# A change to a kernel

A Trainium2 kernel in Tile. Each change is traced through the code before it is run; then its result is given, and at the end why.

## The inputs

From the reference program:

~~~python
D_MODEL = 1024
BATCH = 1
SEQ = 1024
DEPTH = 2
DEC_BATCH = 1
DEC_SEQ = 512
PAST_LEN = 128
N_EVEN = (DEPTH + 1) // 2
N_ODD = DEPTH // 2
BLOCK = 128
ROPE_THETA = 10000.0
EPS = 1e-6
HEAD_DIM = 64
CONV_CH = D_MODEL // 2
CONV_WIDTH = 31
SWA_HEADS = (D_MODEL // 2) // HEAD_DIM
SWA_KV_HEADS = 2
WINDOW = 128
DIFF_HEADS = (D_MODEL // 2) // (2 * HEAD_DIM)
DIFF_WIDTH = DIFF_HEADS * 2 * HEAD_DIM
SSM_INNER = D_MODEL // 2
SSM_HEAD_DIM = 64
SSM_HEADS = SSM_INNER // SSM_HEAD_DIM
SSM_GROUPS = 2
SSM_STATE = 128
SSM_CONV = 5
SSM_CHUNK = 128
SSM_CONV_DIM = SSM_INNER + 2 * SSM_GROUPS * SSM_STATE
EVEN_SPLITS = (2 * CONV_CH, CONV_CH, SWA_HEADS * HEAD_DIM, SWA_KV_HEADS * HEAD_DIM,
               SWA_KV_HEADS * HEAD_DIM, SWA_HEADS * HEAD_DIM)
ODD_SPLITS = (DIFF_WIDTH, DIFF_WIDTH, DIFF_WIDTH, DIFF_WIDTH,
              SSM_INNER, SSM_CONV_DIM, SSM_HEADS, SSM_HEADS)
IN_EVEN = sum(EVEN_SPLITS)
IN_ODD = sum(ODD_SPLITS)
F32 = jnp.float32
~~~

The reference program's inputs, by name, type and shape:

~~~text
x_prompt: float32 [1, 1024, 1024]
x_sample: float32 [1, 512, 1024]
norm_g: float32 [2, 1024]
w_in0: float32 [1, 1024, 2816]
conv_w: float32 [1, 31, 512]
conv_b: float32 [1, 512]
conv_ln_g: float32 [1, 512]
conv_ln_b: float32 [1, 512]
sink: float32 [1, 8]
w_out0: float32 [1, 1024, 1024]
w_in1: float32 [1, 1024, 3600]
lambda_q1: float32 [1, 64]
lambda_k1: float32 [1, 64]
lambda_q2: float32 [1, 64]
lambda_k2: float32 [1, 64]
diff_norm_g: float32 [1, 128]
ssm_conv_w: float32 [1, 5, 1024]
ssm_conv_b: float32 [1, 1024]
dt_bias_f: float32 [1, 8]
dt_bias_b: float32 [1, 8]
a_log_f: float32 [1, 8]
a_log_b: float32 [1, 8]
d_skip: float32 [1, 8]
ssm_norm_g: float32 [1, 512]
w_out1: float32 [1, 1024, 1024]
final_norm_g: float32 [1024]
~~~

## The kernel

This version passes the check below. Parts that the changes do not touch are left out, as marked.

~~~python
import math
from contextlib import ExitStack
import numpy as np
import concourse.bass as bass
import concourse.tile as tile
from concourse import mybir
from concourse._compat import with_exitstack
F32 = mybir.dt.float32
F32R = mybir.dt.float32r
AF = mybir.ActivationFunctionType
ALU = mybir.AluOpType
AX = mybir.AxisListType
PSUM = bass.MemoryType.PSUM
DRAM = bass.MemoryType.DRAM
P = 128
DM = 1024
KT = DM // P
CH = 512
# ... lines 19 to 21 left out
PC_G0, PC_G1, PC_GF, PC_CB, PC_LG, PC_LB = 0, 8, 16, 24, 28, 32
PC_CW = 36
PC_SB = PC_CW + 124
PC_SW = PC_SB + 8
PC_DG = PC_SW + 40
PC_SG = PC_DG + 1
PC_DTB = PC_SG + 4
PC_AL = PC_DTB + 1
NPRM = PC_AL + 1
# ... lines 31 to 42 stand in the diff
@with_exitstack
def trunk_kernel(ctx, tc, x_p, x_s, w0, w1, wdt, wo0, wo1, prm_d, row_d, cos_d, sin_d, cst_d, dlt_d, y_p, y_s):
    nc = tc.nc
    V, S, G, T_ = nc.vector, nc.scalar, nc.gpsimd, nc.tensor
    dma = nc.sync.dma_start
    def pool(name, bufs, **kw):
        return ctx.enter_context(tc.tile_pool(name=name, bufs=bufs, **kw))
    cp = pool("cp", 1)
    wp = pool("wp", 3)
    tp = pool("tp", 2)
    xp = pool("xp", 6)
    dp = pool("dp", 1, space=DRAM)
    pp = pool("pp", 1, space=PSUM)
    cnt = [0]
# ... lines 57 to 63 stand in the diff
        st = ExitStack()
        if name is not None:
            ph["sb"], ph["ps"] = PHASES[name]
            kw = {} if not ph.get("on") else {"reuse_waits": "tile"}
            ph["on"] = True
            ph["sbp"] = st.enter_context(tc.tile_pool(name="s" + name, bufs=1, **kw))
            ph["psp"] = st.enter_context(tc.tile_pool(name="p" + name, bufs=1, space=PSUM, **kw))
        ph["stack"] = st
    def sb(tag, shape, dt=F32):
        if tag in SHARED:
# ... lines 74 to 85 stand in the diff
    def x16():
        return xp.tile([P, KT, CH], F32R, tag="x16", name=nm("x16"))
    def tiny(n, tag, bufs=3):
        return tp.tile([P, n], F32, tag=tag, name=nm(tag), bufs=bufs)
    def const(shape, name, src=None, dt=F32):
        t = cp.tile(list(shape), dt, tag=name, name=name)
        if src is not None:
            dma(out=t, in_=src)
        return t
    def dram(shape, name, dt=F32):
        return dp.tile(list(shape), dt, tag=name, name=name)
    PAIR = (P, 2, CH)
    QUAD = (P, 4, P)
    HEADS = (P, 8, 64)
    prm = const([P, NPRM], "prm", prm_d)
# ... lines 101 to 109 left out
    def xin(g):
        s, c = CHUNKS[g]
        return SQ[s][0].rearrange("(k p) t -> p k t", p=P)[:, :, c * CH:(c + 1) * CH]
    def yout(g):
        s, c = CHUNKS[g]
        return SQ[s][1].rearrange("(k p) t -> p k t", p=P)[:, :, c * CH:(c + 1) * CH]
    def pos(g):
        c = CHUNKS[g][1]
        return slice(c * CH, (c + 1) * CH)
    def tok(g):
        return slice(g * CH, (g + 1) * CH)
    TT = 3 * CH
    NBT = TT // P
    R = NBT * 8
    x1d = dram([P, KT, TT], "x1d")
    x2d = dram([P, KT, TT], "x2d")
    catd = [dram([P, KT, TT], f"cat{i}d") for i in range(2)]
    qd = [dram([4, P, TT], f"q{i}d") for i in range(2)]
    kd = [dram([1 if i == 0 else 4, P, TT], f"k{i}d") for i in range(2)]
    vd = [dram([1 if i == 0 else 4, P, NBT, P], f"v{i}d") for i in range(2)]
# ... lines 130 to 136 stand in the diff
    def rstd_of(ssq, n, scale):
        v = tiny(12, "v")
        V.tensor_scalar(out=v[:, 0:n], in0=ssq, scalar1=scale, scalar2=EPS, op0=ALU.mult, op1=ALU.add)
        r = tiny(12, "r")
        G.tensor_tensor(out=r[:, 0:n], in0=v[:, 0:n], in1=mhalf[:, 0:n], op=ALU.pow)
        return r
    def tok_sum(slabs, n=4):
        acc = pm("ms", (P, 12))[:, 0:n]
        for t in range(n):
            for i, sl in enumerate(slabs):
# ... lines 147 to 163 stand in the diff
                                   in1=bc, op0=ALU.mult, op1=ALU.mult)
    def wide(tag="y6"):
        return sb(tag, (P, 3, CH)) if tag == "y6" else sb("a", (P, 3, CH + 30))[:, :, 0:CH]
    def norm_first(g):
        x, acc = [], None
        for k, n in ((0, 3), (3, 3), (6, 2)):
            t = wide()[:, 0:n, :]
            dma(out=t, in_=xin(g)[:, k:k + n, :])
            sq = wide("a")[:, 0:n, :]
            S.activation(out=sq, in_=t, func=AF.Square)
            if acc is None:
                acc = sq
            else:
                V.tensor_tensor(out=acc[:, 0:n, :], in0=acc[:, 0:n, :], in1=sq, op=ALU.add)
            x += [(t, k, n)]
        V.tensor_tensor(out=acc[:, 0, :], in0=acc[:, 0, :], in1=acc[:, 2, :], op=ALU.add)
        bc = tok_bcast(rstd_of(tok_sum([acc[:, 0, :], acc[:, 1, :]]), 4, 1.0 / DM))
        xh, xl = x16(), x16()
        for t, k, n in x:
            scaled(t, PC_G0, k, bc, n)
            split_into(t, xh[:, k:k + n, :], xl[:, k:k + n, :], G if k == 3 else V)
        return xh, xl
    HK = KT // 2
    def load_w(src, n=P):
        r = []
        for i in range(2):
            raw = sb("wr", (P, HK, P))[:, :, 0:n]
            wh, wl = (wp.tile([P, HK, P], F32R, tag=tg, name=nm(tg))[:, :, 0:n] for tg in ("wh", "wl"))
            dma(out=raw, in_=src[:, HK * i:HK * i + HK, :])
            S.activation(out=wh, in_=raw, func=AF.Copy)
            G.tensor_tensor(out=wl, in0=raw, in1=wh.bitcast(F32), op=ALU.subtract)
            r.append((wh, wl))
        return r
    def proj(w, x, m=P):
        xh, xl = x
        acc = pm("pj")[0:m, :]
        for k in range(KT):
            wh, wl = w[k // HK]
            kk = k % HK
            T_.matmul(acc, wh[:, kk, :], xh[:, k, :], start=(k == 0), stop=False)
            T_.matmul(acc, wh[:, kk, :], xl[:, k, :], start=False, stop=False)
            T_.matmul(acc, wl[:, kk, :], xh[:, k, :], start=False, stop=(k == KT - 1))
        return acc
    phase("A1")
# ... lines 208 to 210 left out
    def load_cs():
        for n, src in (("cos", cos_d), ("sin", sin_d)):
            cs_[n] = sb("cs", (P, 1024))
            dma(out=cs_[n], in_=src)
    load_cs()
    cr = const([P, 3, P], "cr", dt=F32R)
    ngt = sb("fir", (P, 2, P))
    dma(out=ngt, in_=cst_d[:, 5:7, :])
    V.tensor_copy(out=cr[:, 0, :], in_=ident)
    V.tensor_copy(out=cr[:, 1:3, :], in_=ngt)
# ... lines 221 to 223 left out
    V.tensor_scalar(out=cwh[:, :, 0:31], in0=prm[:, PC_CW:PC_CW + 124].rearrange("p (j t) -> p j t", j=4), scalar1=0.5,
                    scalar2=None, op0=ALU.mult)
    cws = const([P, 4, 16], "cws")
    V.tensor_tensor(out=cws, in0=cwh[:, :, 0::2], in1=cwh[:, :, 1::2], op=ALU.add)
    cb2 = const([P, 4], "cb2")
    V.tensor_scalar(out=cb2, in0=prm[:, PC_CB:PC_CB + 4], scalar1=2.0, scalar2=None, op0=ALU.mult)
    dgs = const([P, 1], "dgs")
    V.tensor_scalar(out=dgs, in0=prm[:, PC_DG:PC_DG + 1], scalar1=1.0 - LAM_INIT, scalar2=None, op0=ALU.mult)
    nsink = const([P, 8], "nsink")
    V.tensor_scalar(out=nsink, in0=rows[:, RW_SINK:RW_SINK + 8], scalar1=-1.0, scalar2=None, op0=ALU.mult)
    acoef = const([40, 1], "acoef")
    S.activation(out=acoef, in_=prm[0:40, PC_AL:PC_AL + 1], func=AF.Exp)
    V.tensor_scalar(out=acoef, in0=acoef, scalar1=-1.0, scalar2=None, op0=ALU.mult)
    lt0 = sb("fir", (P, 2, 2, 64))
    dma(out=lt0.rearrange("p a b d -> p (a b d)"), in_=row_d[0, RW_LAM:RW_LAM + 256].partition_broadcast(P))
    lpr = sb("fir", (P, 2, 64))
    V.tensor_tensor(out=lpr, in0=lt0[:, :, 0, :], in1=lt0[:, :, 1, :], op=ALU.mult)
    ls = const([P, 2], "ls")
    V.tensor_reduce(out=ls, in_=lpr, axis=AX.X, op=ALU.add)
    S.activation(out=ls, in_=ls, func=AF.Exp)
# ... lines 244 to 252 stand in the diff
            dma(out=t, in_=dlt_d)
            V.tensor_copy(out=r, in_=t[:, 0:512].rearrange("p (a b) -> p a b", a=4))
            V.tensor_copy(out=l, in_=t[:, 512:768].rearrange("p (a b) -> p a b", a=2))
            rk.append(r)
            lk.append(l)
    xn += [norm_first(1), norm_first(2)]
    def gate(acc, dst):
        t = sb("e2", (P, CH))
        S.activation(out=t, in_=acc, func=AF.Silu)
        dma(out=dst, in_=t)
    def gate2(acc, dst):
        t = sb("e2", (P, CH))
        S.activation(out=t, in_=acc, func=AF.Tanh, scale=0.5)
        V.scalar_tensor_tensor(out=t, in0=t, scalar=1.0, in1=acc, op0=ALU.add, op1=ALU.mult)
        dma(out=dst, in_=t)
    def rope(acc, scale, g, dst):
        cs = pos(g)
        r, rs = sb("e2", (P, CH)), sb("e2", (P, CH))
        S.activation(out=r, in_=acc, func=AF.Copy, scale=scale)
# ... lines 272 to 274 left out
        V.tensor_tensor(out=r, in0=r, in1=cs_["cos"][:, cs], op=ALU.mult)
        G.tensor_tensor(out=rs, in0=rs, in1=cs_["sin"][:, cs], op=ALU.mult)
        V.tensor_tensor(out=r, in0=r, in1=rs, op=ALU.add)
        dma(out=dst[:, tok(g)], in_=r)
    def to_tok(src, n=4):
        pt = pm("tr", (P, n, P))
        for t in range(n):
            T_.transpose(pt[:, t, :], src[:, t * P:(t + 1) * P], ident)
        return pt
    def vproj(acc, g, dst):
        vt = sb("e2", (P, CH))
        S.activation(out=vt, in_=acc, func=AF.Copy)
        pt = to_tok(vt)
        vo = sb("e2", QUAD)
        S.activation(out=vo, in_=pt, func=AF.Copy)
        dma(out=dst[:, 4 * g:4 * g + 4, :], in_=vo)
# ... lines 291 to 293 left out
    def padded(pad):
        a = sb("a", (P, 3, CH + 2 * pad))
        for g, o in ((0, 0), (1, pad + CH), (2, 0), (2, pad + CH)):
            V.memset(a[:, g, o:o + pad], 0.0)
        return a
    def halo(a, pad):
        V.tensor_copy(out=a[:, 0, pad + CH:2 * pad + CH], in_=a[:, 1, pad:2 * pad])
        V.tensor_copy(out=a[:, 1, 0:pad], in_=a[:, 0, CH:CH + pad])
    cv, cvs = [], {}
    def glu_units(j):
        st_ = {}
# ... lines 305 to 313 left out
        return st_, [lambda g=g: one(g) for g in range(3)]
    def conv_units(j, st_):
        def begin():
            a = st_["a"]
            halo(a, 15)
            xs = sb("xs", (P, 3, 271))
            V.tensor_tensor(out=xs, in0=a[:, :, 0::2], in1=a[:, :, 1::2], op=ALU.add)
            st_["xs"] = xs
            f = [sb("fir", (P, 3, n)) for n in (256, 257, 256)]
            st_["f"] = f
            V.tensor_scalar(out=f[0], in0=a[:, :, 1:512:2], scalar1=cwh[:, j, 0:1],
                            scalar2=prm[:, PC_CB + j:PC_CB + j + 1], op0=ALU.mult, op1=ALU.add)
            V.tensor_scalar(out=f[1], in0=a[:, :, 0:513:2], scalar1=cwh[:, j, 1:2], scalar2=None, op0=ALU.mult)
            V.tensor_scalar(out=f[2], in0=xs[:, :, 0:256], scalar1=cws[:, j, 0:1], scalar2=cb2[:, j:j + 1],
                            op0=ALU.mult, op1=ALU.add)
        def taps(s0, s1):
            a, xs, f = st_["a"], st_["xs"], st_["f"]
            for t in range(s0, s1):
                V.scalar_tensor_tensor(out=f[0], in0=a[:, :, 2 * t + 1:2 * t + 512:2], scalar=cwh[:, j, 2 * t:2 * t + 1],
                                       in1=f[0], op0=ALU.mult, op1=ALU.add)
                if t < 15:
                    V.scalar_tensor_tensor(out=f[1], in0=a[:, :, 2 * t:2 * t + 513:2],
                                           scalar=cwh[:, j, 2 * t + 1:2 * t + 2], in1=f[1], op0=ALU.mult, op1=ALU.add)
                V.scalar_tensor_tensor(out=f[2], in0=xs[:, :, t:t + 256], scalar=cws[:, j, t:t + 1],
                                       in1=f[2], op0=ALU.mult, op1=ALU.add)
        def end():
            f = st_["f"]
            y = sb("y6", (P, 3, CH))
            V.tensor_tensor(out=y[:, :, 1::2], in0=f[0], in1=f[1][:, :, 1:257], op=ALU.add)
            V.tensor_tensor(out=f[0], in0=f[0], in1=f[1][:, :, 0:256], op=ALU.add)
            V.tensor_tensor(out=y[:, :, 0::2], in0=f[2], in1=f[0], op=ALU.subtract)
            cv.append(y)
            if j == 1:
                cvs["s"] = wide()
            if j:
                V.tensor_tensor(out=cvs["s"], in0=cv[0] if j == 1 else cvs["s"], in1=y, op=ALU.add)
        return [begin] + [lambda i=i: taps(i, i + 3) for i in range(1, 16, 3)] + [end]
    def spread(r):
        o = wide()
        for g in range(3):
            bc = pm("ms", (P, CH))
            for t in range(4):
                T_.matmul(bc[:, t * P:(t + 1) * P], r[:, 4 * g + t:4 * g + t + 1].to_broadcast([P, P]), ident,
                          start=True, stop=True)
            S.activation(out=o[:, g, :], in_=bc, func=AF.Copy)
        return o
    def conv_ln():
# ... lines 361 to 363 left out
        V.tensor_scalar(out=mu, in0=tok_sum([flat(sm)], 12), scalar1=1.0 / 512, scalar2=None, op0=ALU.mult)
        bc = spread(mu)
        for j in range(4):
            V.tensor_tensor(out=cv[j], in0=cv[j], in1=bc, op=ALU.subtract)
            sq = sm if j == 0 else wide("a")
            S.activation(out=sq, in_=cv[j], func=AF.Square)
            if j:
                V.tensor_tensor(out=sm, in0=sm, in1=sq, op=ALU.add)
        bc = spread(rstd_of(tok_sum([flat(sm)], 12), 12, 1.0 / 512))
        for j in range(4):
            gt = wide("a")
            dma(out=gt, in_=gd[0][:, j, :].rearrange("p (g t) -> p g t", g=3))
            V.tensor_tensor(out=cv[j], in0=cv[j], in1=bc, op=ALU.mult)
            S.activation(out=cv[j], in_=cv[j], func=AF.Silu, scale=prm[:, PC_LG + j:PC_LG + j + 1],
# ... lines 378 to 405 stand in the diff
        t0, T = g0 * CH, ncs * CH
# ... lines 407 to 418 stand in the diff
            q = load_q(CH, lambda d, t: dma(out=d.rearrange("p (j t) -> p j t", j=4),
                                            in_=qd[0][:, 64 * t:64 * t + 64, tq].rearrange("j p t -> p j t")))
            q = q.rearrange("p g (j t) -> p g j t", j=4)
            nmx = tiny(8, "nmx")
            oacc = pm("ms", QUAD)
            for g in range(2):
                hr = slice(64 * g, 64 * g + 64)
                hs = slice(4 * g, 4 * g + 4)
                den = tiny(4, "den")
                prs = []
# ... lines 429 to 435 stand in the diff
                        T_.matmul(o[:, (nk - 1) * P:nk * P], ident_r, neg_hi, start=False, stop=True)
                    mx = nmx[:, 4 * g + j:4 * g + j + 1]
                    V.tensor_reduce(out=mx, in_=o, axis=AX.X, op=ALU.max, negate=True)
                    V.tensor_tensor(out=mx, in0=mx, in1=nsink[:, 4 * g + j:4 * g + j + 1], op=ALU.min)
                    pr = sb("pr", (P, 384))[:, 0:nk * P]
                    S.activation(out=pr, in_=o, func=AF.Exp, bias=mx, accum_out=den[:, j:j + 1])
                    prs.append(pr)
                es = tiny(4, "es")
                V.tensor_tensor(out=es, in0=nmx[:, hs], in1=rows[:, RW_SINK + 4 * g:RW_SINK + 4 * g + 4], op=ALU.add)
                S.activation(out=es, in_=es, func=AF.Exp)
                V.tensor_tensor(out=den, in0=den, in1=es, op=ALU.add)
                V.reciprocal(out=den, in_=den)
                for j in range(4):
                    G.tensor_scalar(out=prs[j], in0=prs[j], scalar1=den[:, j:j + 1], scalar2=1.0, op0=ALU.mult,
                                    op1=ALU.mult)
                for kb in range(nk):
                    pt = pm("tr", QUAD)
                    for j in range(4):
                        T_.transpose(pt[:, j, :], prs[j][:, kb * P:(kb + 1) * P], ident)
                    pT = sb("pT", QUAD)
                    if kb % 2 == 0:
                        S.activation(out=pT, in_=pt, func=AF.Copy)
                    else:
                        V.tensor_copy(out=pT, in_=pt)
                    T_.matmul(oacc[hr], vtok[:, k0 + kb, hr], pT, start=(kb == 0), stop=(kb == nk - 1))
            ot = sb("m2", QUAD)
# ... lines 462 to 483 stand in the diff
            V.tensor_tensor(out=rt, in0=proj(w, st_["c"]), in1=rt, op=ALU.add)
            dma(out=spill[:, j, tok(g)], in_=rt)
            if j == 0:
                S.activation(out=st_["ss"], in_=rt, func=AF.Square)
            else:
# ... lines 489 to 507 stand in the diff
    def xbc(j):
        w = load_w(w1[j])
        a = padded(2)
        for g in GO:
            S.activation(out=a[:, g, 2:2 + CH], in_=proj(w, xn[g]), func=AF.Copy)
        halo(a, 2)
        acc = sb("y6", (P, 3, CH))
        wc = PC_SW + 5 * j
        V.tensor_scalar(out=acc, in0=a[:, :, 0:CH], scalar1=prm[:, wc:wc + 1],
                        scalar2=prm[:, PC_SB + j:PC_SB + j + 1], op0=ALU.mult, op1=ALU.add)
        for t in range(1, 5):
            V.scalar_tensor_tensor(out=acc, in0=a[:, :, t:t + CH],
                                   scalar=prm[:, wc + t:wc + t + 1], in1=acc, op0=ALU.mult, op1=ALU.add)
        S.activation(out=acc, in_=acc, func=AF.Silu)
        if j >= 4:
            dma(out=bcd[:, j - 4, :], in_=acc.rearrange("p g t -> p (g t)"))
        if j < 6:
            for g in range(3):
                pt = to_tok(acc[:, g, :])
                vo = sb("m2", QUAD)
                S.activation(out=vo, in_=pt, func=AF.Copy)
# ... lines 529 to 532 left out
    def dtproj():
        wd = load_w(wdt, 40)
        xb, e, u = (sb("a", (P, 3, CH))[0:40] for _ in range(3))
        for g in GO:
            V.tensor_scalar(out=xb[:, g, :], in0=proj(wd, xn[g], 40), scalar1=prm[0:40, PC_DTB:PC_DTB + 1], scalar2=None,
                            op0=ALU.add)
        V.scalar_tensor_tensor(out=e, in0=xb, scalar=-1.0, in1=xb, op0=ALU.mult, op1=ALU.max)
        S.activation(out=e, in_=e, func=AF.Exp, scale=-1.0)
        V.tensor_scalar(out=u, in0=e, scalar1=1.0, scalar2=None, op0=ALU.add)
        V.scalar_tensor_tensor(out=e, in0=u, scalar=-1.0, in1=e, op0=ALU.add, op1=ALU.subtract)
        S.activation(out=u, in_=u, func=AF.Ln)
        V.tensor_tensor(out=u, in0=u, in1=e, op=ALU.subtract)
        V.scalar_tensor_tensor(out=u, in0=xb, scalar=0.0, in1=u, op0=ALU.max, op1=ALU.add)
        V.tensor_scalar(out=e, in0=u, scalar1=acoef, scalar2=None, op0=ALU.mult)
        for g in range(3):
            for src, dst in ((u, d_t), (e, a_t)):
                pt = pm("tr", (P, 4, 40))
                for t in range(4):
                    T_.transpose(pt[:, t, :], src[:, g, t * P:(t + 1) * P], ident[0:40, 0:40])
                for f in range(2):
                    V.tensor_copy(out=dst[:, f, 4 * g:4 * g + 4, :], in_=pt[:, :, 32 * f:32 * f + 8])
        for f, mats in enumerate(((m_le, m_gt, ones), (m_ge, m_lt, ones))):
            pd = pm("tr", (P, 3, NBT, 8))
            for i, m in enumerate(mats):
                T_.matmul(pd[:, i], m, a_t[:, f], start=True, stop=True)
            S.activation(out=ed[:, f], in_=pd, func=AF.Exp)
        V.tensor_tensor(out=ed[:, :, 1], in0=ed[:, :, 1], in1=d_t, op=ALU.mult)
        for f in range(2):
            pc = pm("tr", (P, 2, P))[0:R]
            T_.matmul(pc[:, 0, :], a_t[:, f], m_le if f == 0 else m_ge, start=True, stop=True)
            T_.transpose(pc[:, 1, :], d_t[:, f].rearrange("p b h -> p (b h)"), ident)
            ac = sb("m2", (P, 2, P))[0:R]
            V.tensor_copy(out=ac[:, 0, :], in_=pc[:, 0, :])
            V.tensor_scalar(out=ac[:, 1, :], in0=pc[:, 1, :], scalar1=1e-37, scalar2=None, op0=ALU.max)
            S.activation(out=ac[:, 1, :], in_=ac[:, 1, :], func=AF.Ln)
            V.tensor_tensor(out=ac[:, 1, :], in0=ac[:, 1, :], in1=ac[:, 0, :], op=ALU.subtract)
            pr = sb("a", (P, 2, 3, P), F32R)[0:R]
            for i in range(3):
                V.tensor_copy(out=pr[:, :, i, :], in_=ac)
                if i < 2:
                    V.tensor_tensor(out=ac, in0=ac, in1=pr[:, :, i, :].bitcast(F32), op=ALU.subtract)
            prf = pr.bitcast(F32)
            for i in range(3):
                dma(out=acd[f, i], in_=prf[:, 0, i, :])
                dma(out=nld[f, :, 4 * i:4 * i + 4, :], in_=prf[:, 1, i, :])
    def bch(a):
        return a.unsqueeze(2).to_broadcast([P, 8, 64])
    def ssd_units(s):
        _, _, g0, ncs = SQ[s]
        b0, NB = g0 * 4, ncs * 4
        st_ = {"prev": None}
        def load_x(b):
            t = sb("x3", (P, 768))
            dma(out=t, in_=xbd[:, b0 + b, :])
            return t
        def state(xb, b, f):
            xd = sb("xd", HEADS)
            G.tensor_tensor(out=xd, in0=xb[:, 0:512].rearrange("p (h d) -> p h d", h=8), in1=bch(ed[:, f, 1, b0 + b, :]),
                            op=ALU.mult)
            acc = pm("ms", HEADS)
            for g in range(2):
                T_.matmul(acc[:, 4 * g:4 * g + 4, :], xb[:, 512 + P * g:512 + P * g + P], xd[:, 4 * g:4 * g + 4, :],
                          start=True, stop=True)
            nx = sb("nx", HEADS)
            if st_["prev"] is None:
                V.tensor_copy(out=nx, in_=acc)
            else:
                V.tensor_tensor(out=nx, in0=st_["prev"], in1=bch(ed[:, f, 2, b0 + b, :]), op=ALU.mult)
                V.tensor_tensor(out=nx, in0=nx, in1=acc, op=ALU.add)
            st_["prev"] = nx
        def back(b):
            if b == NB - 1:
                st_["prev"] = None
            state(load_x(b), b, 1)
            dma(out=pvd[:, b0 + b - 1, :], in_=st_["prev"].rearrange("p h d -> p (h d)"))
        def main(b):
            if b == 0:
                st_["prev"] = None
            xb = load_x(b)
            bc = sb("bc", QUAD)
            dma(out=bc, in_=bcd[:, :, (b0 + b) * P:(b0 + b + 1) * P])
# ... lines 614 to 629 stand in the diff
                S.activation(out=e, in_=sg, func=AF.Exp)
                es.append(e)
            V.tensor_tensor(out=es[0], in0=es[0], in1=es[1], op=ALU.add)
            cb = pm("tr", (P, 2, P))
            for g in range(2):
                T_.matmul(cb[:, g, :], bc[:, g, :], bc[:, 2 + g, :], start=True, stop=True)
            mv = es[0].rearrange("p (g h) l -> p g h l", g=2)
            V.tensor_tensor(out=mv, in0=mv, in1=cb.unsqueeze(2).to_broadcast([P, 2, 4, P]), op=ALU.mult)
            y = sb("y", HEADS)
            G.tensor_tensor(out=y, in0=x8, in1=bch(rows[:, RW_DS:RW_DS + 8]), op=ALU.mult)
            yd = pm("ms", HEADS)
            for h in range(8):
                T_.matmul(yd[:, h, :], es[0][:, h, :], x8[:, h, :], start=True, stop=True)
            V.tensor_tensor(out=y, in0=y, in1=yd, op=ALU.add)
            prevs = [st_["prev"], None]
            if b < NB - 1:
                pb = sb("pb", HEADS)
                dma(out=pb, in_=pvd[:, b0 + b, :].rearrange("p (h d) -> p h d", h=8))
                prevs[1] = pb
            for f in range(2):
                if prevs[f] is None:
                    continue
                yo = pm("ms", HEADS)
                for g in range(2):
                    T_.matmul(yo[:, 4 * g:4 * g + 4, :], bc[:, 2 + g, :], prevs[f][:, 4 * g:4 * g + 4, :],
                              start=True, stop=True)
                t = sb("t", HEADS)
                V.tensor_tensor(out=t, in0=yo, in1=bch(ed[:, f, 0, b0 + b, :]), op=ALU.mult)
                V.tensor_tensor(out=y, in0=y, in1=t, op=ALU.add)
# ... lines 659 to 698 stand in the diff
                st_["o"] = sb("m2", (P, CH))
            q = st_["q"]
            qs = slice((b % 4) * P, (b % 4 + 1) * P)
            nmx, den = tiny(2, "nmx2"), tiny(2, "den2")
            prs = []
            for t in range(2):
                hr = slice(64 * t, 64 * t + 64)
                sct = pm("sc", PAIR)[:, 0:ncs, :]
# ... lines 707 to 713 stand in the diff
                prs.append(pr)
            V.reciprocal(out=den, in_=den)
            V.tensor_tensor(out=den[:, 1:2], in0=den[:, 1:2], in1=nlam, op=ALU.mult)
            G.tensor_scalar(out=prs[1], in0=prs[1], scalar1=den[:, 1:2], scalar2=1.0, op0=ALU.mult, op1=ALU.mult)
            V.scalar_tensor_tensor(out=prs[0], in0=prs[0], scalar=den[:, 0:1], in1=prs[1], op0=ALU.mult, op1=ALU.add)
            oacc = pm("ms", (P, P))
            for kc in range(ncs):
                pt = to_tok(prs[0][:, kc, :])
                pT = sb("pT", QUAD)
                if kc == 0:
                    S.activation(out=pT, in_=pt, func=AF.Copy)
                else:
                    V.tensor_copy(out=pT, in_=pt)
                for i in range(4):
                    kt = 4 * kc + i
                    T_.matmul(oacc, vtok[:, kt, :], pT[:, i, :], start=(kt == 0), stop=(kt == NB - 1))
            S.activation(out=st_["o"][:, qs], in_=oacc, func=AF.Copy)
            if b % 4 == 3:
                o = st_["o"]
                g = g0 + b // 4
                sq = sb("m2", (P, CH))
                S.activation(out=sq, in_=o, func=AF.Square)
                bc = tok_bcast(rstd_of(tok_sum([sq]), 4, 1.0 / P))
                V.scalar_tensor_tensor(out=o, in0=o, scalar=dgs, in1=bc, op0=ALU.mult, op1=ALU.mult)
                dma(out=catd[1][:, h, tok(g)], in_=o)
        return [start] + [lambda b=b: block(b) for b in (range(NB) if cs is None else range(4 * cs, 4 * cs + 4))]
    def merge(a, f):
        na, nf, j = len(a), len(f), 0
        for i, u in enumerate(a):
            u()
            while j < nf and (j + 1) * na <= (i + 1) * nf:
                f[j]()
                j += 1
        for u in f[j:]:
            u()
    def tile_units(i, w, fn, order=(2, 0, 1)):
        st_ = {}
        def one(g):
            if g == order[0]:
                st_["w"] = load_w(w[i])
            fn(proj(st_["w"], xn[g]), g)
        return [lambda g=g: one(g) for g in order]
    N3 = (0, 1, 2)
    def kqv0(i):
        if i == 0:
            return tile_units(8, w0, lambda acc, g: rope(acc, 1.0, g, kd[0][0]), N3)
        if i == 1:
            return tile_units(9, w0, lambda acc, g: vproj(acc, g, vd[0][0]), N3)
        return tile_units(8 + i, w0, lambda acc, g: rope(acc, 0.125, g, qd[0][i - 2]), N3)
    def ag(j):
        return tile_units(18 + j, w0, lambda acc, g: gate(acc, gd[0][:, j, tok(g)]), N3)
    def bg(j):
        return tile_units(14 + j, w0, lambda acc, g: gate2(acc, gd[1][:, j, tok(g)]), N3)
    def run(us):
        for u in us:
            u()
    gl = [glu_units(j) for j in range(4)]
    cu = [conv_units(j, gl[j][0]) for j in range(4)]
    run(gl[0][1])
    merge(gl[1][1] + ag(0), cu[0])
    merge(gl[2][1] + ag(1), cu[1])
    merge(gl[3][1] + ag(2), cu[2])
    merge(ag(3) + kqv0(2) + kqv0(3), cu[3])
    conv_ln()
    run(kqv0(0) + kqv0(1) + kqv0(4) + kqv0(5))
    phase("A2")
    res0 = lambda g, j: xin(g)[:, j, :]
    so = [out_units(wo0, lambda g=g: cat_load(catd[0], gd[1], 4, g), res0, x1d, g) for g in range(3)]
    uS, uP = swa_units(1), swa_units(0)
    merge(uS + uP[:3], bg(0) + bg(1) + bg(2) + bg(3))
    merge(uP[3:6], so[2][1])
    out_norm(so[2][0], x1d, 2, PC_G1, False)
# ... lines 786 to 793 stand in the diff
        xbc(j)
    def kqv1(h):
        return (tile_units(8 + 3 * h, w1, lambda acc, g: rope(acc, 1.0, g, kd[1][h]))
# ... lines 797 to 824 stand in the diff
    n = len(cols) // 128
    a = np.asarray(w)[:, cols].reshape(8, 128, n, 128)
    return np.ascontiguousarray(a.transpose(2, 1, 0, 3))
def _cols(v):
    return np.asarray(v).reshape(-1, 128).T
def _rope_tables():
    inv = (np.float32(1.0) / np.power(np.float32(10000.0), np.arange(0, 64, 2, dtype=np.float32) / np.float32(64)))
    f = np.arange(1024, dtype=np.float32)[:, None] * inv.astype(np.float32)[None, :]
    c, s = np.cos(f.astype(np.float64)).T, np.sin(f.astype(np.float64)).T
# ... lines 834 to 836 left out
def _consts():
# ... lines 838 to 842 left out
    m.append(np.where(c < r, big, np.float32(0)))
    m.append(np.where(c > r, big, np.float32(0)))
# ... lines 845 to 852 left out
def kernel(**inputs):
# ... lines 854 to 872 left out
    wo1 = inp["w_out1"][0]
    prm = np.zeros((128, NPRM), np.float32)
    prm[:, PC_G0:PC_G0 + 8] = _cols(inp["norm_g"][0])
# ... lines 876 to 908 left out
    args = [nc.dram_tensor(k, v.shape, mybir.dt.from_np(v.dtype), kind="ExternalInput").ap() for k, v in arrays.items()]
    for k, n in (("out_p", 1024), ("out_s", 512)):
        args.append(nc.dram_tensor(k, (1024, n), F32, kind="ExternalOutput").ap())
# ... lines 912 to 915 left out
~~~

## The check

Each version is built for the chip and then run in the instruction-level simulator with its race detector on. The run must end, and the outputs must be finite and agree with the reference within bounds. A version can fail by a data race, a semaphore race, a deadlock, NaN or inf, wrong values, a read of memory that it has not written, or a refusal by the build. The simulator fills memory that was never written with NaN and refuses most reads of bytes that still belong to an earlier tile. Tile gives a tile its slot at its first write; tiles of one tag take their slots in the order in which the code first writes them, while other ready work may be reordered; a deadlock over slots is found when the kernel is built.

## Change 1, to the kernel above

~~~diff
--- before.py
+++ after.py
@@ -31,12 +31,12 @@
 RW_SINK, RW_DS, RW_LAM = 0, 8, 16
 NROW = 16 + 256
 PHASES = {
-    "A1": (dict(cs=2, a=2, xs=1, fir=3, y6=6), dict(px=4)),
-    "A2": (dict(k4=3, v4=1, q4=2, raw=2, pr=8, m2=3, pT=3, ss=1, ct=3), dict(s1=3, t2=1)),
-    "B1a": (dict(ct=5, ss=1, m2=4, a=3, y6=2), dict(px=4)),
-    "B1b": (dict(rk=2, lk=2, cs=2, p4=3, x3=2, bc=2, rt=2, xd=2, y=2, t=2, nx=2, pb=2, yc=2), dict(sg=1, px=2)),
-    "B2": (dict(k4=3, v4=1, q4=2, raw=2, pr=4, m2=3, pT=3, ss=1, ct=2), dict(sc=2)),
-    "O1": (dict(m2=4, ct=6, ss=1), dict(px=4)),
+    "A1": (dict(cs=2, a=2, xs=1, fir=3, y6=6), dict(pjx=4)),
+    "A2": (dict(k4=3, v2=1, v4=1, q6=2, raw=2, pr=8, m2=3, pT=3, ss=1, ct=3), dict(s1=3, trx=1)),
+    "B1a": (dict(ct=5, ss=1, m2=4, a=3, y6=2), dict(pjx=4)),
+    "B1b": (dict(rk=4, lk=4, cs=2, p4=4, x3=2, bc=2, rt=1, xd=2, y=2, t=1, nx=4, pb=1, yc=1, zt=1), dict(sg=1, msx=2)),
+    "B2": (dict(k4=4, v2=1, v4=1, q6=2, raw=2, pr=4, m2=2, pT=2, ss=1, ct=2), dict(sc=2)),
+    "O1": (dict(m2=4, ct=8, ss=1), dict(pjx=4)),
 }
 SHARED = dict(wr=3, e2=4, bcs=1)
 BANKS = dict(pj=2, tr=1, ms=1)
@@ -57,7 +57,7 @@
     def nm(s):
         cnt[0] += 1
         return f"{s}_{cnt[0]}"
-    ph = {"n": 0, "t": 0}
+    ph = {}
     def phase(name):
         if "stack" in ph:
             ph["stack"].close()
@@ -74,12 +74,11 @@
             return wp.tile(list(shape), dt, tag=tag, name=nm(tag), bufs=SHARED[tag])
         return ph["sbp"].tile(list(shape), dt, tag=tag, name=nm(tag), bufs=ph["sb"][tag])
     def pm(tag, shape=(P, CH)):
-        if tag == "pj" and "px" in ph["ps"]:
-            n = ph["n"] = (ph["n"] + 1) % (BANKS["pj"] + ph["ps"]["px"])
-            tag = "pj" if n < BANKS["pj"] else "px"
-        if tag == "tr" and "t2" in ph["ps"]:
-            ph["t"] ^= 1
-            tag = ("tr", "t2")[ph["t"]]
+        extra = ph["ps"].get(tag + "x", 0)
+        if extra:
+            n = ph[tag] = (ph.get(tag, -1) + 1) % (BANKS[tag] + extra)
+            if n >= BANKS[tag]:
+                tag += "x"
         if tag in BANKS:
             return pp.tile(list(shape), F32, tag=tag, name=nm(tag), bufs=BANKS[tag])
         return ph["psp"].tile(list(shape), F32, tag=tag, name=nm(tag), bufs=ph["ps"][tag])
@@ -130,7 +129,6 @@
     gd = [dram([P, 4, TT], f"g{i}d") for i in range(4)]
     xbd = dram([P, NBT, 768], "xbd")
     bcd = dram([P, 4, TT], "bcd")
-    ytd = dram([P, 4, TT], "ytd")
     pvd = dram([P, NBT, CH], "pvd")
     acd = dram([2, 3, R, P], "acd")
     nld = dram([2, NBT * 2, 12, P], "nld")
@@ -147,17 +145,23 @@
                 T_.matmul(acc[:, t:t + 1], sl[:, t * P:(t + 1) * P], ones[:, 0:1],
                           start=(i == 0), stop=(i == len(slabs) - 1))
         return acc
-    def tok_bcast(r, n=4):
+    def tok_bcast(r, n=4, copy=True):
         bc = pm("ms", (P, n * P))
         for t in range(n):
             T_.matmul(bc[:, t * P:(t + 1) * P], r[:, t:t + 1].to_broadcast([P, P]), ident,
                       start=True, stop=True)
+        if not copy:
+            return bc
         o = sb("bcs", (P, n * P))
         S.activation(out=o, in_=bc, func=AF.Copy)
         return o
-    def split_into(x, xh, xl, eng):
-        S.activation(out=xh, in_=x, func=AF.Copy)
-        eng.tensor_tensor(out=xl, in0=x, in1=xh.bitcast(F32), op=ALU.subtract)
+    def split_into(x, xh, xl, eng, g=None):
+        if g is None:
+            S.activation(out=xh, in_=x, func=AF.Copy)
+            eng.tensor_tensor(out=xl, in0=x, in1=xh.bitcast(F32), op=ALU.subtract)
+        else:
+            S.activation(out=xh, in_=x, func=AF.Copy, scale=g)
+            V.scalar_tensor_tensor(out=xl, in0=x, scalar=g, in1=xh.bitcast(F32), op0=ALU.mult, op1=ALU.subtract)
     def scaled(x, gcol, k, bc, n=2):
         for i in range(n):
             V.scalar_tensor_tensor(out=x[:, i, :], in0=x[:, i, :], scalar=prm[:, gcol + k + i:gcol + k + i + 1],
@@ -244,9 +248,9 @@
     nlam = const([P, 1], "nlam")
     V.tensor_tensor(out=nlam, in0=ls[:, 1:2], in1=ls[:, 0:1], op=ALU.subtract)
     V.tensor_scalar(out=nlam, in0=nlam, scalar1=-LAM_INIT, scalar2=None, op0=ALU.add)
-    rk, lk = [], []
+    rk, lk, cyc = [], [], {"n": -1}
     def load_rk():
-        for i in range(2):
+        for i in range(4):
             r = sb("rk", (35, 4, P), F32R)
             l = sb("lk", (35, 2, P), F32R)
             t = sb("p4", (P, 768))[0:35]
@@ -378,28 +382,28 @@
                          bias=prm[:, PC_LB + j:PC_LB + j + 1])
             G.tensor_tensor(out=cv[j], in0=cv[j], in1=gt, op=ALU.mult)
             dma(out=catd[0][:, j, :], in_=flat(cv[j]))
-    def load_k(tag, src, t0, T):
-        kk, kl = [], sb(tag, (P, T), F32R)
+    def load_k(src, t0, T):
+        kk = []
         for t in range(2):
-            hr = slice(64 * t, 64 * t + 64)
+            lr = slice(64 - 64 * t, 128 - 64 * t)
             raw = sb("raw", (P, T))
             for a in range(2):
-                dma(out=raw[64 * a:64 * a + 64], in_=src[hr, t0:t0 + T])
-            kt = sb(tag, (P, T), F32R)
+                dma(out=raw[64 * a:64 * a + 64], in_=src[64 * t:64 * t + 64, t0:t0 + T])
+            kt = sb("k4", (P, T), F32R)
             S.activation(out=kt, in_=raw, func=AF.Copy)
-            G.tensor_tensor(out=kl[hr], in0=raw[hr], in1=kt[hr].bitcast(F32), op=ALU.subtract)
+            V.tensor_tensor(out=kt[lr], in0=raw[lr], in1=kt[lr].bitcast(F32), op=ALU.subtract)
             kk.append(kt)
-        return kk, kl
+        return kk
     def load_q(n, srcs):
         raw = sb("raw", (P, 2, n))
         for t in range(2):
             for a in range(2):
                 srcs(raw[64 * a:64 * a + 64, t], t)
-        q = sb("q4", (P, 2, n), F32R)
-        S.activation(out=q, in_=raw, func=AF.Copy)
+        q = sb("q6", (P, 3, n), F32R)
+        S.activation(out=q[:, 0:2], in_=raw, func=AF.Copy)
         for t in range(2):
-            lr = slice(64 - 64 * t, 128 - 64 * t)
-            V.tensor_tensor(out=q[lr, t], in0=raw[lr, t], in1=q[lr, t].bitcast(F32), op=ALU.subtract)
+            hr = slice(64 * t, 64 * t + 64)
+            V.tensor_tensor(out=q[hr, 2], in0=raw[hr, t], in1=q[hr, t].bitcast(F32), op=ALU.subtract)
         return q
     def swa_units(s):
         _, _, g0, ncs = SQ[s]
@@ -407,12 +411,12 @@
         NB = T // P
         st_ = {}
         def start():
-            st_["k"], st_["kl"] = load_k("k4", kd[0][0], t0, T)
-            vt = sb("v4", (P, NB, P))
+            st_["k"] = load_k(kd[0][0], t0, T)
+            vt = sb(f"v{NB // 2}", (P, NB, P))
             dma(out=vt, in_=vd[0][0, :, t0 // P:t0 // P + NB, :])
             st_["v"] = vt
         def block(b):
-            kk, kl, vtok = st_["k"], st_["kl"], st_["v"]
+            kk, vtok = st_["k"], st_["v"]
             k0, k1 = max(b - 1, 0), min(b + 2, NB)
             nk = k1 - k0
             tq = slice(t0 + b * P, t0 + (b + 1) * P)
@@ -429,7 +433,7 @@
                 for j in range(4):
                     o = pm("s1")[:, 0:nk * P]
                     T_.matmul(o, q[:, g, j, :], kk[g][:, k0 * P:k1 * P], start=True, stop=False)
-                    T_.matmul(o, q[hr, g, j, :], kl[hr, k0 * P:k1 * P], start=False, stop=False)
+                    T_.matmul(o, q[hr, 2, j, :], kk[g][hr, k0 * P:k1 * P], start=False, stop=False)
                     if k0 < b:
                         T_.matmul(o[:, 0:P], ident_r, neg_lo, start=False, stop=(k1 == b + 1))
                     if k1 > b + 1:
@@ -462,22 +466,23 @@
             S.activation(out=ot, in_=oacc, func=AF.Copy)
             dma(out=catd[0][:, 4:8, tq], in_=ot)
         return [start] + [lambda b=b: block(b) for b in range(NB)]
-    def cat_load(cat, gts, k0, g):
+    def cat_load(cat, gts, k0, g, gcol=None):
         xh, xl = x16(), x16()
-        for k in range(0, KT, 2):
-            t = sb("ct", PAIR)
-            dma(out=t, in_=cat[:, k:k + 2, tok(g)])
+        for k in range(KT):
+            t = sb("ct", (P, CH))
+            dma(out=t, in_=cat[:, k, tok(g)])
             if 0 <= k - k0 < 4:
-                u = sb("ct", PAIR)
-                dma(out=u, in_=gts[:, k - k0:k - k0 + 2, tok(g)])
+                u = sb("ct", (P, CH))
+                dma(out=u, in_=gts[:, k - k0, tok(g)])
                 V.scalar_tensor_tensor(out=t, in0=t, scalar=0.5, in1=u, op0=ALU.mult, op1=ALU.mult)
-            split_into(t, xh[:, k:k + 2, :], xl[:, k:k + 2, :], V if k % 4 else G)
+            gk = None if gcol is None or k < 4 else prm[:, gcol + k - 4:gcol + k - 3]
+            split_into(t, xh[:, k, :], xl[:, k, :], V if k % 3 else G, gk)
         return xh, xl
     def out_units(wo, load, res, spill, g):
         st_ = {}
+        def begin():
+            st_["c"], st_["ss"] = load(), sb("ss", (P, CH))
         def tile_(j):
-            if j == 0:
-                st_["c"], st_["ss"] = load(), sb("ss", (P, CH))
             w = load_w(wo[j])
             rt = sb("e2", (P, CH))
             dma(out=rt, in_=res(g, j))
@@ -489,19 +494,19 @@
                 sq = sb("m2", (P, CH))
                 S.activation(out=sq, in_=rt, func=AF.Square)
                 V.tensor_tensor(out=st_["ss"], in0=st_["ss"], in1=sq, op=ALU.add)
-        return st_, [lambda j=j: tile_(j) for j in range(KT)]
+        return st_, [begin] + [lambda j=j: tile_(j) for j in range(KT)]
     def out_norm(st_, spill, g, gcol, last):
         bc = tok_bcast(rstd_of(tok_sum([st_["ss"]]), 4, 1.0 / DM))
         if not last:
             xh, xl = x16(), x16()
-        for k in range(0, KT, 2):
-            t = sb("ct", PAIR)
-            dma(out=t, in_=spill[:, k:k + 2, tok(g)])
-            scaled(t, gcol, k, bc)
+        for k in range(KT):
+            t = sb("ct", (P, CH))
+            dma(out=t, in_=spill[:, k, tok(g)])
+            V.scalar_tensor_tensor(out=t, in0=t, scalar=prm[:, gcol + k:gcol + k + 1], in1=bc, op0=ALU.mult, op1=ALU.mult)
             if last:
-                dma(out=yout(g)[:, k:k + 2, :], in_=t)
+                dma(out=yout(g)[:, k, :], in_=t)
             else:
-                split_into(t, xh[:, k:k + 2, :], xl[:, k:k + 2, :], V if k % 4 else G)
+                split_into(t, xh[:, k, :], xl[:, k, :], V if k % 3 else G)
         if not last:
             xn[g] = (xh, xl)
     GO = (2, 0, 1)
@@ -614,16 +619,18 @@
             x8 = xb[:, 0:512].rearrange("p (h d) -> p h d", h=8)
             es = []
             for f in range(2):
-                lt = tp.tile([12, 2, P], F32, tag="lt", name=nm("lt"), bufs=2)
-                dma(out=lt, in_=nld[f, 2 * (b0 + b):2 * (b0 + b) + 2].rearrange("a r l -> r a l"))
-                V.tensor_copy(out=lk[f][0:12], in_=lt)
+                c = cyc["n"] = (cyc["n"] + 1) % 4
                 sg = pm("sg", (P, 8, P))
                 for h in range(2):
                     rt = sb("rt", QUAD)
+                    r = rk[2 * (c % 2) + h]
                     dma(out=rt[32:35], in_=acd[f, :, 8 * (b0 + b) + 4 * h:8 * (b0 + b) + 4 * h + 4, :])
-                    V.tensor_copy(out=rk[h][32:35], in_=rt[32:35])
+                    if h == 0:
+                        dma(out=rt[0:12, 0:2], in_=nld[f, 2 * (b0 + b):2 * (b0 + b) + 2].rearrange("a r l -> r a l"))
+                        V.tensor_copy(out=lk[c][0:12], in_=rt[0:12, 0:2])
+                    V.tensor_copy(out=r[32:35], in_=rt[32:35])
                     o = sg[:, 4 * h:4 * h + 4, :]
-                    T_.matmul(o, lk[f][:, h, :], rk[h], start=True, stop=False)
+                    T_.matmul(o, lk[c][:, h, :], r, start=True, stop=False)
                     T_.matmul(o, ident_r, (neg_lo if f == 0 else neg_hi).unsqueeze(1).to_broadcast([P, 4, P]),
                               start=False, stop=True)
                 e = sb("p4", (P, 8, P))
@@ -659,40 +666,28 @@
             if b < NB - 1:
                 state(xb, b, 0)
             pt = to_tok(y.rearrange("p h d -> p (h d)"))
+            ts = slice((b0 + b) * P, (b0 + b + 1) * P)
+            z = sb("zt", QUAD)
+            dma(out=z, in_=gd[2][:, :, ts])
             yc = sb("yc", QUAD)
-            S.activation(out=yc, in_=pt, func=AF.Copy)
-            dma(out=ytd[:, :, (b0 + b) * P:(b0 + b + 1) * P], in_=yc)
+            V.tensor_tensor(out=yc, in0=pt, in1=z, op=ALU.mult)
+            S.activation(out=z, in_=yc, func=AF.Square)
+            bcp = tok_bcast(rstd_of(tok_sum([z[:, j, :] for j in range(4)], 1), 1, 1.0 / 512), 1, False)
+            V.tensor_tensor(out=yc, in0=yc, in1=bcp.unsqueeze(1).to_broadcast([P, 4, P]), op=ALU.mult)
+            dma(out=catd[1][:, 4:8, ts], in_=yc)
         return [lambda b=b: back(b) for b in range(NB - 1, 0, -1)] + [lambda b=b: main(b) for b in range(NB)]
-    def ssd_gate(g):
-        acc, ys = None, []
-        for i in range(2):
-            y = sb("q4", PAIR)
-            z = sb("raw", PAIR)
-            dma(out=y, in_=ytd[:, 2 * i:2 * i + 2, tok(g)])
-            dma(out=z, in_=gd[2][:, 2 * i:2 * i + 2, tok(g)])
-            V.scalar_tensor_tensor(out=y, in0=y, scalar=0.5, in1=z, op0=ALU.mult, op1=ALU.mult)
-            S.activation(out=z, in_=y, func=AF.Square)
-            if acc is None:
-                acc = z
-            else:
-                V.tensor_tensor(out=acc, in0=acc, in1=z, op=ALU.add)
-            ys.append(y)
-        bc = tok_bcast(rstd_of(tok_sum([acc[:, 0, :], acc[:, 1, :]]), 4, 1.0 / 512))
-        for i in range(2):
-            scaled(ys[i], PC_SG, 2 * i, bc)
-            dma(out=catd[1][:, 4 + 2 * i:6 + 2 * i, tok(g)], in_=ys[i])
     def diff_units(s, h, cs=None):
         _, _, g0, ncs = SQ[s]
         t0, T = g0 * CH, ncs * CH
         NB = T // P
         st_ = {}
         def start():
-            st_["k"], st_["kl"] = load_k("k4", kd[1][h], t0, T)
-            vt = sb("v4", (P, NB, P))
+            st_["k"] = load_k(kd[1][h], t0, T)
+            vt = sb(f"v{NB // 2}", (P, NB, P))
             dma(out=vt, in_=vd[1][h, :, t0 // P:t0 // P + NB, :])
             st_["v"] = vt
         def block(b):
-            kk, kl, vtok = st_["k"], st_["kl"], st_["v"]
+            kk, vtok = st_["k"], st_["v"]
             if b % 4 == 0:
                 st_["q"] = load_q(CH, lambda d, t: dma(out=d, in_=qd[1][h, 64 * t:64 * t + 64,
                                                                          t0 + b * P:t0 + b * P + CH]))
@@ -707,7 +702,7 @@
                 for kc in range(ncs):
                     ks = slice(kc * CH, (kc + 1) * CH)
                     T_.matmul(sct[:, kc, :], q[:, t, qs], kk[t][:, ks], start=True, stop=False)
-                    T_.matmul(sct[:, kc, :], q[hr, t, qs], kl[hr, ks], start=False, stop=True)
+                    T_.matmul(sct[:, kc, :], q[hr, 2, qs], kk[t][hr, ks], start=False, stop=True)
                 V.tensor_reduce(out=nmx[:, t:t + 1], in_=sct, axis=AX.XY, op=ALU.max, negate=True)
                 pr = sb("pr", (P, ncs, CH))
                 S.activation(out=pr, in_=sct, func=AF.Exp, bias=nmx[:, t:t + 1], accum_out=den[:, t:t + 1])
@@ -786,8 +781,9 @@
     merge(uP[6:], so[0][1][:5])
     run(so[0][1][5:])
     phase("B1a")
+    run(so[1][1][:1])
     out_norm(so[0][0], x1d, 0, PC_G1, False)
-    run(so[1][1])
+    run(so[1][1][1:])
     out_norm(so[1][0], x1d, 1, PC_G1, False)
     dtproj()
     for j in range(8):
@@ -797,28 +793,35 @@
                 + tile_units(9 + 3 * h, w1, lambda acc, g: rope(acc, 0.125, g, qd[1][h]))
                 + tile_units(10 + 3 * h, w1, lambda acc, g: vproj(acc, g, vd[1][h])))
     def zg(j):
-        return tile_units(20 + j, w1, lambda acc, g: gate2(acc, gd[2][:, j, tok(g)]))
+        return tile_units(20 + j, w1, lambda acc, g: gate(acc, gd[2][:, j, tok(g)]))
     def cg(h):
         return tile_units(24 + h, w1, lambda acc, g: gate2(acc, gd[3][:, h, tok(g)]))
+    run(zg(0) + zg(1) + zg(2) + zg(3))
     phase("B1b")
     load_cs()
     load_rk()
-    merge(ssd_units(0) + ssd_units(1), kqv1(0) + kqv1(1) + kqv1(2) + kqv1(3))
+    sS, sP = ssd_units(1), ssd_units(0)
+    units = []
+    for i in range(0, 16):
+        units += sP[i:i + 1] + (sS[i // 2:i // 2 + 1] if i % 2 == 0 else [])
+    merge(units, kqv1(0) + kqv1(1) + kqv1(2) + kqv1(3))
     phase("B2")
     res1 = lambda g, j: x1d[:, j, tok(g)]
-    so = [out_units(wo1, lambda g=g: cat_load(catd[1], gd[3], 0, g), res1, x2d, g) for g in range(3)]
-    d0, d1, d2 = [], [], []
+    so = [out_units(wo1, lambda g=g: cat_load(catd[1], gd[3], 0, g, PC_SG), res1, x2d, g) for g in range(3)]
+    dS, dP = [], []
     for h in range(4):
-        d0 += diff_units(1, h)
-        d1 += diff_units(0, h, 0)
-        d2 += diff_units(0, h, 1)
-    merge(d0, zg(0) + zg(1) + zg(2) + zg(3))
-    merge(d1, cg(0) + cg(1) + [lambda: ssd_gate(2)] + cg(2) + [lambda: ssd_gate(0)] + cg(3) + [lambda: ssd_gate(1)])
-    merge(d2, so[2][1] + [lambda: out_norm(so[2][0], x2d, 2, PC_GF, True)] + so[0][1][:5])
-    run(so[0][1][5:])
+        dS += diff_units(1, h)
+        dP += diff_units(0, h)
+    merge(dS, cg(0) + cg(1))
+    merge(dP[:18], cg(2) + cg(3))
+    merge(dP[18:], so[2][1])
+    run(so[0][1][:1])
+    out_norm(so[2][0], x2d, 2, PC_GF, True)
+    run(so[0][1][1:])
     phase("O1")
+    run(so[1][1][:1])
     out_norm(so[0][0], x2d, 0, PC_GF, True)
-    run(so[1][1])
+    run(so[1][1][1:])
     out_norm(so[1][0], x2d, 1, PC_GF, True)
     phase(None)
 def _tiles(w, cols):
~~~

### Trace

1. Hunks in order.
 - PHASES: new tags `v2`, `q6`, `zt`, `pjx`, `trx`, `msx`; new counts.
 - `pm`: one rotation rule for every tag.
 - `ytd` dropped.
 - `tok_bcast` may return PSUM; `split_into` takes a scale.
 - `load_rk`: four `rk`/`lk` tiles, with counter `cyc`.
 - `load_k`/`load_q`: low parts move from `kl` into `kt[lr]` and from `q[lr, t]` into `q[hr, 2]`.
 - swa and diff matmuls use the new layout, with V tiles tagged `v2`/`v4`.
 - `cat_load`/`out_norm`: single-k tiles; `gcol` folded in.
 - `out_units`: separate `begin`.
 - ssd `main`: new staging and an inline gated norm; `ssd_gate` dropped.
 - Driver: `zg` moves to B1a, P and S ssd streams interleave, `begin` runs before some `out_norm` calls.

2. PSUM banks. The shared pool holds `pj=2, tr=1, ms=1`, 4 banks. A1, B1a and O1 add `pjx=4`, giving 8. A2 adds `s1=3, trx=1`, giving 8. B1b has `sg` of (P,8,P), 4 KiB or 2 banks, plus `msx=2`, giving 8. B2 has `sc=2` of 2 banks each, giving 8. In `pm`, tag "ms" gives n = 0, 1, 2: "ms", "msx", "msx". Keys "pj", "tr" and "ms" in `ph` collide with none of "sb", "ps", "on", "sbp", "psp", "stack". All fit.

3. SBUF, largest phases, KiB per partition.
 - A2 before: 12+4+8+8+12+6+6+2+12 = 70. After: k4 12, v2 2, v4 4, q6 12, raw 8, pr 12, m2 6, pT 6, ss 2, ct 6 = 70.
 - B1b after: rk 8, lk 4, cs 8, p4 16, x3 6, bc 4, rt 2, xd 4, y 4, t 2, nx 8, pb 2, yc 2, zt 2 = 72.
 - B2 after: 16+2+4+12+8+16+4+4+2+4 = 72.
 The old maximum was 70, so a phase grows by 2 KiB (2048 bytes). The removed `lt` in `tp` was 2 slots of 2·128·4 = 1024 bytes, 2048 in all. The peak is therefore what the passing kernel had.

4. Score algebra. For t=0, `lr` is 64:128. `raw` holds the same 64 rows in both halves; `kt` gets the high part everywhere, then `kt[lr]` becomes raw minus high. So 0:64 is k-high and 64:128 is k-low. `q[:, 0:2]` is q-high in both halves, and `q[hr, 2]` is q-low. The first matmul gives qh·kh + qh·kl and the second, on `hr`, gives ql·kh. For t=1, `hr` is 64:128, k-high is there and k-low is in 0:64: the same three products. Every part of slab 2 is written (hr for t=0 and for t=1). The vector operands share start partitions, so no mixed-quadrant pair arises. Both matmul operands start at the same partition. Values hold.

5. Could the cycling of `rk`/`lk` read a wrong or unwritten row? Main call 1 uses c=0 (rk 0,1; lk 0) and c=1 (rk 2,3; lk 1); call 2 uses c=2 (rk 0,1; lk 2) and c=3. All four pairs come from the same `dlt_d` table, with no dependence on f or h. `rt[0:12, 0:2]` has shape [12,2,128], equal to the nld slice, and is written before its copy to `lk[c][0:12]` at h=0; h=1 reuses `lk[c]`. Copies read only `rt[32:35]` and `rt[0:12, 0:2]`, both just written. Rows 0:32 of rk and 12:35 of lk stay as loaded. Each overwrite follows tracked reads. Closed.

6. Interleaved streams. P has 7 + 8 = 15 units and S has 3 + 4 = 7; i=0..15 emits all of both (the slices at P 15 and S 7 are empty). Can `nx=4` strand a state? The order is S_k, P, P, S_{k+1}: with S_k in slot 0, P in 1 and 2, S_{k+1} takes 3 and reads 0. The following P needs a slot, and 0 is free after that read. `st_["prev"]` is per stream. `pvd` blocks written by `back` precede `main` in each stream: P writes 6..0 before main 0, S writes 10..8 before its main 0. The single-slot `t`, `rt`, `pb`, `yc`, `zt` are each finished within one unit, so none is held across another's first write.

7. Inline gate. `gate` gives silu(z) where `gate2` gave 2·silu(z) with 0.5 applied later, so the product is unchanged. `V.tensor_tensor(out=yc, in0=pt, in1=z` has one PSUM input; the later multiply has only `bcp` in PSUM. The Trainium skill's PSUM page allows at most one such tensor input on VectorE. `tok_sum(..., 1)` sums four 128-channel slabs per token, 512 channels, scale 1/512. The weight `PC_SG` returns in `cat_load` for k=4..7 as `gcol + k - 4`. `split_into` then forms round(x·g) and x·g minus it. `gd[2]` is complete because `run(zg(0)...)` sits in B1a, after all three `xn` exist. `catd[1][:, 4:8]` is written for all 12 blocks.

8. Slot cycles. `ss=1`: is `begin` of so[0] in B2, ahead of `out_norm(so[2])`, a deadlock? `sb("ss")` is only called there; its first write is `S.activation(out=st_["ss"]` in tile 0, emitted after `out_norm(so[2])` has read the old one. No cycle. `m2=2` in B2: `o` is held for four blocks while out-unit `sq` tiles pass through the other slot, each released in its own unit. Two live at once is the most, and slots come from a free pool. `ct=2`: t and u of k are each released by work of k alone, before the tiles of k+1 that take their slots. x16: in B1a xn[2], so[1] input and xn[0] make 6; xn[1] follows the release of so[1]'s input after its last proj.

9. Tile read past its phase: `out_norm(so[0][0], ...)` reads `ss` of the A2 pool after `phase("B1a")`, and now so[1]'s `cat_load` writes `ct` first. Does `ct` overwrite it? Releases depend on all accessors of a tile, the late `tok_sum` included, so an overlapping write must wait for it. That read needs only an `ms` bank and no `ct`, so the wait has no cycle. Also, `ss` is among the last tags first used in A2. B2 to O1 has the same form. The pool's exact placement is not printed, which leaves a small doubt.

10. Counts: so[g][1] has 9 units; `[:5]`/`[5:]`, `[:1]`/`[1:]` cover all. dP has 36, split at 18, two heads each. `v2` serves NB=4 and `v4` NB=8.

11. Weighed: no step yields a fault. The riskiest new access is the B1a/O1 `ct` write ahead of the read of the previous phase's `ss`, closed by the release depending on every accessor of `ss`. Next is the interleaved `nx`, closed by `nx=4`. The forecast is that the version passes.

Verdict before the run: it passes the check (chance of passing: 85 in 100).

### Result

The version passed the check.

## Why change 1 passed

A near version deadlocked:

~~~text
DeadlockException: Deadlock detected!
Tile bc_1514_8694 (needed by I-8695, InstDMACopy from kernel.py::618) is waiting for a slot of tag 'bc' of pool 'sB1b' (bufs=2); all of that tag's slots are held by bc_1445_8398, bc_1479_8557.
Tile zt_1498_8626 (needed by I-8627, InstDMACopy from kernel.py::671) is waiting for a slot of tag 'zt' of pool 'sB1b' (bufs=1); all of that tag's slots are held by zt_1464_8467.
Tile nx_1342_7791 (needed by I-7792, InstTensorTensor from kernel.py::605) is waiting for a slot of tag 'nx' of pool 'sB1b' (bufs=2); all of that tag's slots are held by nx_1319_7651, nx_1332_7709.
[cut]
~~~

From that version to this one:

~~~diff
--- before.py
+++ after.py
@@ -35,5 +35,5 @@
     "A2": (dict(k4=3, v2=1, v4=1, q6=2, raw=2, pr=8, m2=3, pT=3, ss=1, ct=3), dict(s1=3, trx=1)),
     "B1a": (dict(ct=5, ss=1, m2=4, a=3, y6=2), dict(pjx=4)),
-    "B1b": (dict(rk=4, lk=4, cs=2, p4=4, x3=2, bc=2, rt=2, xd=2, y=2, t=1, nx=2, pb=1, yc=1, zt=1), dict(sg=1, msx=2)),
+    "B1b": (dict(rk=4, lk=4, cs=2, p4=4, x3=2, bc=2, rt=1, xd=2, y=2, t=1, nx=4, pb=1, yc=1, zt=1), dict(sg=1, msx=2)),
     "B2": (dict(k4=4, v2=1, v4=1, q6=2, raw=2, pr=4, m2=2, pT=2, ss=1, ct=2), dict(sc=2)),
     "O1": (dict(m2=4, ct=8, ss=1), dict(pjx=4)),
~~~

The riskiest place is the interleaving of the two state chains: `units += sP[i:i + 1] + (sS[i // 2:i // 2 + 1] if i % 2 == 0 else [])`. Each stream keeps its last state in its own `st_["prev"]`. The next state is first written by `V.tensor_tensor(out=nx, in0=st_["prev"], ...)`, which reads the old tile while it fills the new one.

One stream alone therefore needs two `nx` slots. The earlier kernel ran `ssd_units(0) + ssd_units(1)` one after the other, and `nx=2` was enough there. Interleaved, after P's first and S's first `back`, P's second needs a third tile while both earlier ones still have a read to come from the next state of their own stream. The need is three, and `nx=4` covers it.

The near version had `nx=2`. Its message shows this: `nx_1342_7791`, needed by an InstTensorTensor, waits while `nx_1319_7651` and `nx_1332_7709` hold both slots. That these are one state of each stream is likely; the message does not name the streams. The `bc` and `zt` waits fit as followers: the first `main` of each stream has no `prev`, but it reads `pb` from `pvd`, which later `back` states must fill, and it holds its tiles until that is done.

The other edit, `rt` from 2 to 1, is safe because each `rt` is filled and copied out within one pass of `h`. Raising `nx` alone, with `rt=2`, was not run. The deciding rule, that a slot stays held until its tile's readers are done, comes from the message and the stated slot behaviour.

On a chip. No chip run of this version is shown, and a pass in the simulator leaves that open.

The trace in hindsight. The forecast was right. Step 6 decided it: it asked "Can `nx=4` strand a state?" and walked the S, P, P, S order, finding the old S slot free after its read. It did not state the smallest sufficient count, which by the count above is three (not run), so the walk shows that four works without showing that two would fail. The sums of step 3 recount to 70, 70, 72 and 72 KiB, and A1 before comes to 70568 bytes, under 70 KiB. Step 9 rested partly on a guess about pool placement ("a small doubt"). The pass settles for the simulator that the late read of `ss` after `phase("B1a")` is kept safe, and that the interleaved slots form no cycle.

To carry over. When two chains that each carry a tile from step to step are interleaved on one tag, count one held tile per chain plus the one being written, and compare that with the tag's `bufs`.
